# A change to a kernel

A Trainium2 kernel in Tile for eight cores. Each change is traced through the code before it is run; then its result is given, and at the end why.

## The inputs

From the reference program:

~~~python
D_MODEL = 1024
BATCH = 1
SEQ = 1024
DEPTH = 1
D_MIX = 2 * D_MODEL
D_SSM = D_MIX // 2
SSM_HEAD_DIM = 64
SSM_HEADS = D_SSM // SSM_HEAD_DIM
SSM_GROUPS = 2
SSM_HEADS_PER_GROUP = SSM_HEADS // SSM_GROUPS
D_STATE = 128
D_CONV = 5
CHUNK = 128
D_XBC = D_SSM + 2 * SSM_GROUPS * D_STATE
D_ATTN = D_MIX - D_SSM
ATTN_HEADS = 8
ATTN_HEAD_DIM = D_ATTN // ATTN_HEADS // 2
ATTN_V_DIM = 2 * ATTN_HEAD_DIM
Q_BLOCK = 128
D_IN_PROJ = D_SSM + D_XBC + 2 * SSM_HEADS + 4 * D_ATTN
ALPHA = (2.0 * DEPTH) ** 0.25
BETA = (8.0 * DEPTH) ** -0.25
LN_EPS = 1e-5
RMS_EPS = 1e-5
kernel_name = "hybrid_ssd_diffattn_deepnorm_encoder"
_first_inputs = setup_float32
_narrow_inputs = setup_float32
~~~

The reference program's inputs, by name, type and shape, before any split over the cores:

~~~text
x: bfloat16 [1, 1024, 1024]
ln_emb_g: bfloat16 [1024]
ln_emb_b: bfloat16 [1024]
w_in: bfloat16 [1, 1024, 6688]
conv_w: bfloat16 [1, 5, 1536]
conv_b: bfloat16 [1, 1536]
A_log_fwd: bfloat16 [1, 16]
A_log_bwd: bfloat16 [1, 16]
dt_bias_fwd: bfloat16 [1, 16]
dt_bias_bwd: bfloat16 [1, 16]
D_skip: bfloat16 [1, 16]
ssm_norm_g: bfloat16 [1, 1024]
lambda_q1: bfloat16 [1, 64]
lambda_k1: bfloat16 [1, 64]
lambda_q2: bfloat16 [1, 64]
lambda_k2: bfloat16 [1, 64]
subln_g: bfloat16 [1, 128]
w_out: bfloat16 [1, 2048, 1024]
ln_g: bfloat16 [1, 1024]
ln_b: bfloat16 [1, 1024]
~~~

## The kernel

This version passes the check below.

~~~python
import numpy as np
import ml_dtypes
import concourse.bass as bass
from concourse import mybir
from concourse.libnrt import PhysicalAddress, get_dma_mask_from_physical, logical_to_physical_core_id
AF = mybir.ActivationFunctionType
ALU = mybir.AluOpType
AX = mybir.AxisListType
BF = mybir.dt.bfloat16
F32 = mybir.dt.float32
ALLC = ("core_a", "core_b", "hbm")
GROUPS = [list(range(8))]
ALPHA = 2.0 ** 0.25
EPS = 1e-5
LAM_INIT = 0.8 - 0.6
GUARD = 3600.0
def input_shard_spec():
    return {
        "x": (None, ALLC, None),
        "A_log_fwd": (None, ALLC),
        "A_log_bwd": (None, ALLC),
        "dt_bias_fwd": (None, ALLC),
        "dt_bias_bwd": (None, ALLC),
        "D_skip": (None, ALLC),
    }
def _const_tables():
    pos = np.arange(1024)
    blk, off = pos // 128, pos % 128
    qrow = np.zeros((64, 1024), np.float32)
    for i in range(8):
        ind = (blk == i).astype(np.float32)
        qrow[i] = ind
        qrow[8 + i] = ind
        qrow[16 + i] = ind * off
    krow = np.zeros((8, 64, 1024), np.float32)
    dtile = np.zeros((8, 128, 128), np.float32)
    ar = np.arange(128)
    for h in range(8):
        slope = 2.0 ** -(h + 1)
        for i in range(8):
            s = np.sign(i - blk).astype(np.float32)
            krow[h, i] = -slope * s * 128 * (i - blk)
            krow[h, 8 + i] = slope * s * off
            krow[h, 16 + i] = -slope * s
        krow[h, 32:40] = 1.0
        dtile[h] = -slope * np.abs(ar[:, None] - ar[None, :])
    up = (ar[:, None] <= ar[None, :]).astype(np.float32)
    lo = (ar[:, None] >= ar[None, :]).astype(np.float32)
    misc = np.concatenate([np.eye(128, dtype=np.float32), up, lo, ((ar[:, None] % 32) == np.arange(8)[None, :]).astype(np.float32)], axis=1)
    b = ml_dtypes.bfloat16
    return qrow.astype(b), krow.astype(b), dtile.astype(b), misc.astype(b), np.concatenate([np.eye(128, dtype=np.float32), up, lo, np.ones((128, 128), np.float32)], axis=1)
def kernel(tc, ins, outs):
    nc = tc.nc
    out = outs[0]
    qrow_n, krow_n, dtile_n, misc_n, miscf_n = _const_tables()
    qrow_d = nc.inline_tensor(qrow_n, name="c_qrow")
    krow_d = nc.inline_tensor(krow_n, name="c_krow")
    dtile_d = nc.inline_tensor(dtile_n, name="c_dtile")
    misc_d = nc.inline_tensor(misc_n, name="c_misc")
    miscf_d = nc.inline_tensor(miscf_n, name="c_miscf")
    scr = nc.dram_tensor("scr_rows", [32, 128], F32)
    x, w_in, w_out = ins["x"], ins["w_in"], ins["w_out"]
    pid = nc.sync.partition_id()
    grp = pid // 4
    vpid = nc.vector.partition_id()
    import contextlib
    with contextlib.ExitStack() as st:
        pool = st.enter_context(tc.sbuf_pool(name="sb", bufs=1))
        wk = st.enter_context(tc.sbuf_pool(name="wk", bufs=2))
        pa = st.enter_context(tc.psum_pool(name="pa", bufs=2))
        pb = st.enter_context(tc.psum_pool(name="pb", bufs=4))
        st.enter_context(nc.allow_non_contiguous_dma(reason="column slices"))
        st.enter_context(nc.allow_low_precision(reason="bf16 kernel"))
        SHARE = {"res0": "xt", "xac": "pT1",  "xt": "xt", "E": "g8b", "sq2": "pT0", "us": "g2", "R0": "ga4", "R1": "ga5","R2":"ga6","R3":"ga7", "fin0": "pT1", "zt": "pT0", "fin1": "pT0", "hw": "g4a", "H0": "g4a", "H1": "wxs", "wbc": "g4b", "wqk": "g4c", "xe": "g4b", "usq": "g4c",
                 "bca": "g8", "rows": "g8", "dg": "g4d", "cbm": "g4d", "wtm": "g6", "yt": "g6", "cbr": "g4d", "xp": "g2", "u": "g2", "uT": "g2c", "xsT": "g2c", "yT": "g2c"}
        def T(name, shape, dt=BF):
            return pool.tile(shape, dt, name=name, tag=SHARE.get(name, name))
        def PA(dt=F32):
            return pa.tile([128, 1024], dt, name="psa", tag="A")
        def PB(shape, dt=F32):
            return pb.tile(shape, dt, name="psb", tag="B")
        ms = tc.manual_schedule()
        st.enter_context(ms)
        xt = T("xt", [128, 1024])
        nc.sync.dma_start(out=xt[:, 0:512], in_=x[0, :, 0:512])
        nc.scalar.dma_start(out=xt[:, 512:1024], in_=x[0, :, 512:1024])
        smr = T("smr", [64, 128])
        nc.scalar.dma_start(out=smr[0:8, :], in_=ins["ln_emb_g"][:].rearrange("(k p) -> k p", p=128))
        nc.scalar.dma_start(out=smr[8:16, :], in_=ins["ln_emb_b"][:].rearrange("(k p) -> k p", p=128))
        cmisc = T("cmisc", [128, 392])
        nc.scalar.dma_start(out=cmisc[:], in_=misc_d[:, :])
        ident, upm, lom = cmisc[:, 0:128], cmisc[:, 128:256], cmisc[:, 256:384]
        bmask = cmisc[:, 384:392]
        smc = T("smc", [32, 128])
        def wslice(col, n=128):
            return w_in[0, :, bass.ds(col, n)].rearrange("(k p) c -> p k c", p=128)
        wxs = T("wxs", [128, 8, 128])
        nc.sync.dma_start(out=wxs[:], in_=wslice(1024 + 128 * pid))
        wbc = T("wbc", [128, 8, 256])
        nc.sync.dma_start(out=wbc[:, :, 0:128], in_=wslice(2048 + 128 * grp))
        nc.sync.dma_start(out=wbc[:, :, 128:256], in_=wslice(2304 + 128 * grp))
        for j, col in enumerate((128 * pid, 1024 + 128 * grp, 1280 + 128 * grp)):
            nc.sync.dma_start(out=smc[5 * j:5 * j + 5, :], in_=ins["conv_w"][0, :, bass.ds(col, 128)])
            nc.sync.dma_start(out=smc[15 + j:16 + j, :], in_=ins["conv_b"][0:1, bass.ds(col, 128)])
        neghalf = T("neghalf", [128, 8], F32)
        nc.gpsimd.memset(neghalf[:], -0.5)
        zt = T("zt", [128, 512])
        nc.vector.memset(zt[:], 0.0)
        hTs = [T("hT%d" % q, [128, 10, 2, 128]) for q in range(4)]
        for q in range(4):
            nc.gpsimd.memset(hTs[q][:, 0, :, 126:128], 0.0)
            nc.gpsimd.memset(hTs[q][:, 9, :, 0:2], 0.0)
        va = T("va", [128, 8, 130])
        nc.gpsimd.memset(va[:, :, 128:130], 1.0)
        oq = T("oq", [128, 4])
        nc.gpsimd.memset(oq[:], 0.0)
        nc.gpsimd.memset(oq[:, 0:1], 1.0)
        nc.gpsimd.memset(oq[:, 3:4], 1.0)
        mx32 = T("mx32", [32, 32], F32)
        nc.gpsimd.memset(mx32[:], 0.0)
        xp = T("xp", [128, 1028])
        nc.gpsimd.memset(xp[:, 0:2], 0.0)
        nc.gpsimd.memset(xp[:, 1026:1028], 0.0)
        def rsqrt(dst, src, n, scale):
            tmp = wk.tile([128, n], F32, name="rs_t%d" % n)
            nc.vector.tensor_scalar(tmp[:], src, scale, EPS, op0=ALU.mult, op1=ALU.add)
            nc.gpsimd.tensor_tensor(dst, tmp[:], neghalf[:, 0:n], op=ALU.pow)
        st1 = T("st1", [128, 2, 6], F32)
        mv1 = T("mv1", [128, 2], F32)
        rs1 = T("rs1", [128, 1], F32)
        for i in range(2):
            nc.vector.bn_stats(st1[:, i, :], xt[:, i * 512:(i + 1) * 512])
        nc.vector.bn_aggr(mv1[:], st1[:].rearrange("p a b -> p (a b)"))
        rsqrt(rs1[:], mv1[:, 1:2], 1, 1.0)
        xn = T("xn", [128, 1024])
        hTr = [T("hTr%d" % q, [128, 2, 128]) for q in range(4)]
        pwm = PA()
        for i in range(10):
            nc.tensor.matmul(pwm[:, 0:512], lhsT=zt[:, 0:128], rhs=zt[:], start=True, stop=True)
        pgb = PA(BF)
        nc.tensor.transpose(pgb[:, 0:16], smr[0:16, :], ident[0:16, 0:16])
        gb = T("gb", [128, 16], F32)
        nc.scalar.copy(gb[:], pgb[:, 0:16])
        ptx = [PB([128, 256], BF) for q in range(4)]
        for s in range(2):
            nc.vector.tensor_scalar(xn[:, s * 512:(s + 1) * 512], xt[:, s * 512:(s + 1) * 512], mv1[:, 0:1], rs1[:], op0=ALU.subtract, op1=ALU.mult)
        for k in range(8):
            nc.tensor.transpose(ptx[k // 2][:, (k % 2) * 128:(k % 2) * 128 + 128], xn[:, k * 128:(k + 1) * 128], ident)
        for k in (0, 1, 4, 5):
            nc.vector.tensor_scalar(hTr[k // 2][:, k % 2, :], ptx[k // 2][:, (k % 2) * 128:(k % 2) * 128 + 128], gb[:, k:k + 1], gb[:, 8 + k:9 + k], op0=ALU.mult, op1=ALU.add)
        for k in (2, 3, 6, 7):
            nc.scalar.activation(hTr[k // 2][:, k % 2, :], ptx[k // 2][:, (k % 2) * 128:(k % 2) * 128 + 128], AF.Identity, bias=gb[:, 8 + k:9 + k], scale=gb[:, k:k + 1])
        nc.scalar.preload_act_table_set("silu_and_others")
        NCH = 4
        ch = [hTs[s][:, 1:9, :, :].rearrange("p r k t -> p r (k t)") for s in range(NCH)]
        with tc.collective(replica_groups=GROUPS, shared_outs=list(ch), sems=NCH) as cc:
            for s in range(NCH):
                n = cc.remote_dma_broadcast_einops(ch[s], hTr[s][:].rearrange("p k t -> p (k t)"), remote_sem=cc.sems[s], repeat="R p f -> S p R f")
                cc.wait_inc(cc.sems[s], n, acquire=[ch[s]])
        psm = PB([128, 64], BF)
        nc.tensor.transpose(psm[:, 0:18], smc[0:18, :], ident[0:18, 0:18])
        cwc = T("cwc", [128, 18], F32)
        nc.vector.tensor_copy(cwc[:], psm[:, 0:18])
        cwh = T("cwh", [128, 6], F32)
        nc.vector.tensor_scalar(cwh[:, 0:5], cwc[:, 0:5], 0.5, None, op0=ALU.mult)
        nc.vector.tensor_scalar(cwh[:, 5:6], cwc[:, 15:16], 0.5, None, op0=ALU.mult)
        wqk = T("wqk", [128, 8, 256])
        wtm = T("wtm", [128, 8, 384])
        wdt = T("wdt", [128, 8, 32])
        nc.gpsimd.tensor_copy(wdt[0:1, 0, 0:1], hTs[0][0:1, 1, 0, 0:1])
        dg = T("dg", [128, 3, 5, 128])
        for j in (1, 2):
            for k in range(5):
                nc.gpsimd.tensor_scalar(dg[:, j, k, :], ident, cwc[:, 5 * j + k:5 * j + k + 1], 1.0, op0=ALU.mult, op1=ALU.mult)
        nc.sync.dma_start(out=wdt[:], in_=w_in[0, :, 2560:2592].rearrange("(k p) c -> p k c", p=128))
        par = T("par", [128, 10])
        for j, n in enumerate(("A_log_fwd", "A_log_bwd", "dt_bias_fwd", "dt_bias_bwd", "D_skip")):
            nc.sync.dma_start(out=par[:, 2 * j:2 * j + 2], in_=ins[n][0:1, :].to_broadcast([128, 2]))
        nc.sync.dma_start(out=wqk[:, :, 0:128], in_=wslice(2592 + 128 * pid))
        cmf = T("cmf", [128, 512], F32)
        nc.sync.dma_start(out=cmf[:], in_=miscf_d[:, :])
        identf, upf, lof, onesf = (cmf[:, i * 128:(i + 1) * 128] for i in range(4))
        nc.sync.dma_start(out=wqk[:, :, 128:256], in_=wslice(3616 + 128 * pid))
        nc.sync.dma_start(out=wtm[:, :, 0:128], in_=wslice(5664 + 128 * pid))
        nc.sync.dma_start(out=wtm[:, :, 128:256], in_=wslice(0 + 128 * pid))
        nc.sync.dma_start(out=wtm[:, :, 256:384], in_=wslice(4640 + 128 * pid))
        qa = [T("qa0", [128, 1024]), T("qa1", [128, 1024])]
        ka = [T("ka0", [128, 1024]), T("ka1", [128, 1024])]
        nc.sync.dma_start(out=qa[0][64:128, :], in_=qrow_d[:, :])
        nc.sync.dma_start(out=qa[1][0:64, :], in_=qrow_d[:, :])
        kr = krow_d[bass.ds(pid, 1), :, :].rearrange("a p c -> (a p) c")
        nc.sync.dma_start(out=ka[0][64:128, :], in_=kr)
        nc.sync.dma_start(out=ka[1][0:64, :], in_=kr)
        dtile = T("dtile", [128, 128])
        nc.sync.dma_start(out=dtile[:], in_=dtile_d[bass.ds(pid, 1), :, :].rearrange("a p c -> (a p) c"))
        def hrhs(k, half):
            return hTs[k // 2][:, 1 + 4 * half:5 + 4 * half, k % 2, :]
        w4 = vpid % 4
        hw = T("hw", [128, 8, 260])
        wd4 = T("wd4", [128, 8, 4])
        psx = PA()
        psbc = [PB([128, 260]) for j in range(2)]
        psd = PB([128, 512])
        psdv = psd[:, 0:32].rearrange("p (t j) -> p t j", j=4)
        for s in range(4):
            ks = slice(2 * s, 2 * s + 2)
            for a in range(2):
                nc.vector.tensor_copy(hw[:, ks, 2 + a * 128:130 + a * 128], hTs[s][:, bass.ds(2 * w4 + 1 + a, 1), :, :].rearrange("p r k t -> p (r k) t"))
            nc.vector.tensor_copy(hw[:, ks, 0:2], hTs[s][:, bass.ds(2 * w4, 1), :, 126:128].rearrange("p r k t -> p (r k) t"))
            nc.vector.tensor_copy(hw[:, ks, 258:260], hTs[s][:, bass.ds(2 * w4 + 3, 1), :, 0:2].rearrange("p r k t -> p (r k) t"))
            for half in range(2):
                for k in range(2 * s, 2 * s + 2):
                    nc.tensor.matmul(psx[:, half * 512:(half + 1) * 512], lhsT=wxs[:, k, :], rhs=hrhs(k, half), start=(k == 0), stop=(k == 7))
            for j in range(2):
                for k in range(2 * s, 2 * s + 2):
                    nc.tensor.matmul(psbc[j][:], lhsT=wbc[:, k, j * 128:(j + 1) * 128], rhs=hw[:, k, :], start=(k == 0), stop=(k == 7))
        nc.vector.tensor_copy(wd4[:].rearrange("p k (d h) -> p k d h", d=2),
                              wdt[:].rearrange("p k (d h) -> p k d h", d=2)[:, :, :, bass.ds(2 * vpid, 2)])
        bcp = T("bcp", [128, 2, 260])
        for j in range(2):
            nc.vector.tensor_copy(bcp[:, j, :], psbc[j][:])
        nc.scalar.copy(xp[:, 2:514], psx[:, 0:512])
        nc.scalar.copy(xp[:, 514:1026], psx[:, 512:1024])
        for t in range(8):
            for k in range(8):
                nc.tensor.matmul(psdv[:, t, :], lhsT=hTs[k // 2][:, 1 + t, k % 2, :], rhs=wd4[:, k, :], start=(k == 0), stop=(k == 7))
        bco = T("bco", [128, 2, 256])
        bca = T("bca", [128, 8, 512])
        bcT = T("bcT", [128, 4, 2, 256])
        vgrp = vpid // 4
        def BT(c):
            return bcT[:, c // 2, 0, (c % 2) * 128:(c % 2) * 128 + 128]
        def CT(c):
            return bcT[:, c // 2, 1, (c % 2) * 128:(c % 2) * 128 + 128]
        xtm = T("xtm", [128, 8, 128])
        btm = T("btm", [128, 8, 128])
        xsT = T("xsT", [128, 1024])
        def bconv(j):
            ps = PB([128, 256])
            for k in range(5):
                nc.tensor.matmul(ps[:], lhsT=dg[:, 1 + j, k, :], rhs=bcp[:, j, k:k + 256], start=(k == 0), stop=(k == 4))
            nc.scalar.activation(bco[:, j, :], ps[:], AF.Silu, bias=cwc[:, 16 + j:17 + j])
        xac = T("xac", [128, 2, 1024], F32)
        def xconv(k):
            if k == 0:
                nc.vector.tensor_scalar(xac[:, 0, :], xp[:, 0:1024], cwh[:, 0:1], cwh[:, 5:6], op0=ALU.mult, op1=ALU.add)
            else:
                nc.vector.scalar_tensor_tensor(xac[:, 0, :], in0=xp[:, k:k + 1024], scalar=cwh[:, k:k + 1], in1=xac[:, 0, :], op0=ALU.mult, op1=ALU.add)
        def proj_half(ps, j, half, k0=0, k1=8):
            for k in range(k0, k1):
                nc.tensor.matmul(ps[:, half * 512:(half + 1) * 512], lhsT=wqk[:, k, j * 128:(j + 1) * 128], rhs=hrhs(k, half), start=(k == 0), stop=(k == 7))
        bconv(0)
        bconv(1)
        with tc.collective(replica_groups=GROUPS, shared_outs=[bca[:]], sems=1) as cc:
            (r,) = cc.sems
            n = cc.remote_dma_broadcast_einops(bca[:], bco[:].rearrange("p a b -> p (a b)"), remote_sem=r, repeat="R p f -> S p R f")
            cc.wait_inc(r, n, acquire=[bca[:]])
        dtx = T("dtx", [128, 4, 8], F32)
        nc.vector.tensor_tensor(dtx[:], psd[:, 0:32].rearrange("p (t j) -> p j t", j=4), par[:, 4:8].unsqueeze(2).to_broadcast([128, 4, 8]), op=ALU.add)
        dta_ = T("dtabs", [128, 32], F32)
        dtxf = dtx[:].rearrange("p a b -> p (a b)")
        nc.vector.scalar_tensor_tensor(dta_[:], in0=dtxf, scalar=-1.0, in1=dtxf, op0=ALU.mult, op1=ALU.max)
        nc.scalar.preload_act_table_set("natural_log_exp_and_others")
        aneg = T("aneg", [128, 4], F32)
        nc.scalar.activation(aneg[:], par[:, 0:4], AF.Exp)
        nc.scalar.activation(dta_[:], dta_[:], AF.Exp, scale=-1.0)
        nc.scalar.activation(dta_[:], dta_[:], AF.Ln, bias=1.0)
        xconv(0)
        xconv(1)
        xconv(2)
        nc.vector.tensor_scalar(aneg[:], aneg[:], -1.0, None, op0=ALU.mult)
        dt = T("dt", [128, 4, 8], F32)
        dtf = dt[:].rearrange("p a b -> p (a b)")
        nc.vector.scalar_tensor_tensor(dtf, in0=dtxf, scalar=0.0, in1=dta_[:], op0=ALU.max, op1=ALU.add)
        dtA = T("dtA", [128, 4, 8], F32)
        nc.vector.tensor_tensor(dtA[:], dt[:], aneg[:].unsqueeze(2).to_broadcast([128, 4, 8]), op=ALU.mult)
        dtAf = dtA[:].rearrange("p a b -> p (a b)")
        lnd = T("lnd", [128, 32], F32)
        nc.vector.tensor_scalar(lnd[:], dtf, 1e-30, None, op0=ALU.max)
        nc.scalar.activation(lnd[:], lnd[:], AF.Ln)
        psq = PA()
        proj_half(psq, 0, 0)
        proj_half(psq, 0, 1, 0, 2)
        ps = PB([128, 64])
        nc.tensor.matmul(ps[:, 0:16], lhsT=upf, rhs=dtAf[:, 0:16], start=True, stop=True)
        nc.tensor.matmul(ps[:, 16:32], lhsT=lof, rhs=dtAf[:, 16:32], start=True, stop=True)
        nc.tensor.matmul(ps[:, 32:64], lhsT=onesf, rhs=dtAf, start=True, stop=True)
        cs = T("cs", [128, 64], F32)
        nc.vector.tensor_copy(cs[:], ps[:])
        proj_half(psq, 0, 1, 2, 5)
        csT = PB([32, 128])
        nc.tensor.transpose(csT[:], cs[:, 0:32], identf)
        proj_half(psq, 0, 1, 5, 8)
        csr = T("csr", [32, 128], F32)
        nc.vector.tensor_copy(csr[:], csT[:])
        nc.sync.dma_start(out=scr[:, :], in_=csr[:])
        al = T("al", [128, 32], F32)
        nal = T("nal", [128, 32], F32)
        nc.vector.tensor_tensor(al[:], cs[:, 0:32], lnd[:], op=ALU.subtract)
        tmp32 = T("tmp32", [128, 32], F32)
        nc.vector.tensor_tensor(tmp32[:], cs[:, 32:64], al[:], op=ALU.subtract)
        ee = T("ee", [128, 96], F32)
        nc.scalar.activation(ee[:, 64:96], tmp32[:], AF.Exp)
        nc.scalar.activation(ee[:, 0:64], cs[:], AF.Exp)
        ee3 = ee[:].rearrange("p (a c) -> p a c", c=8)
        nc.scalar.preload_act_table_set("exp_and_others")
        nc.vector.tensor_scalar(nal[:], al[:], -1.0, None, op0=ALU.mult)
        xconv(3)
        xconv(4)
        sq2 = T("sq2", [128, 2, 1024])
        sqq, sqk = sq2[:, 0, :], sq2[:, 1, :]
        nc.scalar.mul(qa[0][0:64, :], psq[0:64, :], 0.125)
        nc.scalar.mul(qa[1][64:128, :], psq[64:128, :], 0.125)
        nc.scalar.activation(xac[:, 1, :], xac[:, 0, :], AF.Tanh)
        nc.scalar.activation(sqq, psq[:], AF.Square, scale=0.125)
        nc.vector.scalar_tensor_tensor(xsT[:], in0=xac[:, 1, :], scalar=1.0, in1=xac[:, 0, :], op0=ALU.add, op1=ALU.mult)
        psk = PA()
        proj_half(psk, 1, 0)
        proj_half(psk, 1, 1)
        R = [T("R%d" % j, [128, 8, 128], F32) for j in range(4)]
        scf = scr[:, :].rearrange("a b -> (a b)").unsqueeze(0)
        for j in range(4):
            nc.sync.dma_start(out=R[j][:].rearrange("p a b -> p (a b)"), in_=scf[:, j * 1024:(j + 1) * 1024].to_broadcast([128, 1024]))
        lqk = T("lqk", [128, 4, 64])
        for j, n in enumerate(("lambda_q1", "lambda_k1", "lambda_q2", "lambda_k2")):
            nc.sync.dma_start(out=lqk[:, j, :], in_=ins[n][0:1, :].to_broadcast([128, 64]))
        smg = T("smg", [16, 128])
        nc.sync.dma_start(out=smg[0:8, :], in_=ins["ssm_norm_g"][0, :].rearrange("(k p) -> k p", p=128))
        nc.sync.dma_start(out=smg[8:9, :], in_=ins["subln_g"][0:1, :])
        rows = T("rows", [128, 4, 1024])
        for j, n in enumerate(("ln_emb_g", "ln_emb_b")):
            nc.sync.dma_start(out=rows[:, j, :], in_=ins[n][:].unsqueeze(0).to_broadcast([128, 1024]))
        for j, n in enumerate(("ln_g", "ln_b")):
            nc.sync.dma_start(out=rows[:, 2 + j, :], in_=ins[n][0:1, :].to_broadcast([128, 1024]))
        wo = T("wo", [128, 16, 1024])
        for j in range(4):
            nc.sync.dma_start(out=wo[:, 4 * j:4 * j + 4, :], in_=w_out[0, 512 * j:512 * (j + 1), :].rearrange("(k p) c -> p k c", p=128))
        E = T("E", [128, 32, 128])
        mneg = T("mneg", [128, 2, 128], F32)
        for d, m in enumerate((upf, lof)):
            nc.gpsimd.tensor_scalar(mneg[:, d, :], m, 1e30, -1e30, op0=ALU.mult, op1=ALU.add)
        def RM(j4, eng):
            eng.tensor_tensor(R[j4][:], R[j4][:], mneg[:, j4 // 2, :].unsqueeze(1).to_broadcast([128, 8, 128]), op=ALU.add)
        def EE(j4):
            for jj in range(8 * j4, 8 * j4 + 8):
                nc.scalar.activation(E[:, jj, :], R[j4][:, jj % 8, :], AF.Exp, bias=nal[:, jj:jj + 1])
        xe = T("xe", [128, 8, 2, 128])
        x4 = xtm[:].rearrange("p c (h q) -> p c h q", h=2)
        xD = T("xD", [128, 8, 128])
        nc.scalar.activation(sqk, psk[:], AF.Square)
        nc.scalar.copy(ka[1][64:128, :], psk[64:128, :])
        nc.vector.tensor_copy(ka[0][0:64, :], psk[0:64, :])
        def EM(j4):
            nc.vector.tensor_tensor(E[:, 8 * j4:8 * j4 + 8, :], E[:, 8 * j4:8 * j4 + 8, :], cbr[:], op=ALU.mult)
        H = [T("H%d" % d, [128, 8, 128]) for d in range(2)]
        nc.gpsimd.memset(H[0][:, 0, :], 0.0)
        nc.gpsimd.memset(H[1][:, 7, :], 0.0)
        stps = [T("ss%d" % q, [128, 2, 256]) for q in range(4)]
        def ST(q):
            ps = PB([128, 2, 256])
            for c in range(2):
                nc.tensor.matmul(ps[:, c, :], lhsT=btm[:, 2 * q + c, :], rhs=xe[:, 2 * q + c, :, :].rearrange("p d f -> p (d f)"), start=True, stop=True)
            nc.scalar.copy(stps[q][:], ps[:])
        def HREC(k, d):
            src = (k - 1) if d == 0 else (8 - k)
            dst = k if d == 0 else (7 - k)
            eng = nc.vector
            for h in range(2):
                eng.scalar_tensor_tensor(
                    H[d][:, dst, h * 64:(h + 1) * 64], in0=H[d][:, src, h * 64:(h + 1) * 64],
                    scalar=ee3[:, 4 + 2 * d + h, src:src + 1],
                    in1=stps[src // 2][:, src % 2, d * 128 + h * 64:d * 128 + (h + 1) * 64], op0=ALU.mult, op1=ALU.add)
        gz = T("gz", [128, 8, 256])
        nlam = T("nlam", [128, 1], F32)
        fl = T("fl", [1, 1], mybir.dt.int32)
        mt = T("mt", [32, 32], F32)
        pst_ = {}
        th_ = [T("th%d" % i, [128, 256], F32) for i in range(2)]
        def TM(t):
            ps = PB([128, 384])
            for k in range(8):
                nc.tensor.matmul(ps[:], lhsT=hTs[k // 2][:, 1 + t, k % 2, :], rhs=wtm[:, k, :], start=(k == 0), stop=(k == 7))
            pst_[t] = ps
        def TME(t):
            ps = pst_[t]
            th = th_[t % 2]
            nc.scalar.activation(th[:], ps[:, 0:256], AF.Tanh, scale=0.5)
            nc.scalar.copy(va[:, t, 0:128], ps[:, 256:384])
            nc.vector.scalar_tensor_tensor(gz[:, t, :], in0=th[:], scalar=1.0, in1=ps[:, 0:256], op0=ALU.add, op1=ALU.mult)
        TM(0)
        psn = PB([128, 16])
        for t in range(8):
            nc.tensor.matmul(psn[:, t:t + 1], lhsT=sqq[:, t * 128:(t + 1) * 128], rhs=va[:, 0, 128:129], start=True, stop=True)
        for t in range(8):
            nc.tensor.matmul(psn[:, 8 + t:9 + t], lhsT=sqk[:, t * 128:(t + 1) * 128], rhs=va[:, 0, 128:129], start=True, stop=True)
        mx2 = T("mx2", [128, 2], F32)
        nc.vector.tensor_reduce(mx2[:], psn[:].rearrange("p (a t) -> p a t", a=2), axis=AX.X, op=ALU.max)
        ps = PB([128, 1024], BF)
        for c in range(8):
            nc.tensor.transpose(ps[:, c * 128:(c + 1) * 128], xsT[:, c * 128:(c + 1) * 128], ident)
        nc.vector.tensor_copy(xtm[:].rearrange("p c f -> p (c f)"), ps[:])
        for d in range(2):
            for h in range(2):
                s2 = ee3[:, 8 + 2 * d + h, :].unsqueeze(2).to_broadcast([128, 8, 64])
                nc.gpsimd.tensor_tensor(xe[:, :, d, h * 64:(h + 1) * 64], x4[:, :, h, :], s2, op=ALU.mult)
        nc.vector.tensor_copy(bcT[:].rearrange("p w a t -> p w (a t)"), bca[:, bass.ds(4 * vgrp, 4), :])
        RM(0, nc.vector)
        TME(0)
        TM(1)
        psm2 = PB([2, 128])
        nc.tensor.transpose(psm2[:], mx2[:], identf)
        nc.vector.tensor_reduce(mx32[0:2, 0:1], psm2[:], axis=AX.X, op=ALU.max)
        nc.vector.transpose(mt[:], mx32[:])
        nc.vector.tensor_scalar(fl[:], mt[0:1, 0:1], mt[0:1, 1:2], GUARD, op0=ALU.mult, op1=ALU.is_gt)
        TME(1)
        RM(1, nc.vector)
        EE(0)
        ps = PB([128, 1024], BF)
        for c in range(8):
            nc.tensor.transpose(ps[:, c * 128:(c + 1) * 128], BT(c), ident)
        nc.vector.tensor_copy(btm[:].rearrange("p c f -> p (c f)"), ps[:])
        cbr = T("cbr", [128, 8, 128])
        for q in range(2):
            ps = PB([128, 4, 128])
            for c in range(4):
                nc.tensor.matmul(ps[:, c, :], lhsT=BT(4 * q + c), rhs=CT(4 * q + c), start=True, stop=True)
            nc.scalar.copy(cbr[:, 4 * q:4 * q + 4, :], ps[:])
        TM(2)
        TME(2)
        rv = nc.values_load(fl[0:1, 0:1], engines=[mybir.EngineType.PE, mybir.EngineType.DVE], min_val=0, max_val=1, skip_runtime_bounds_check_because="flag is 0 or 1")
        mxc = T("mxc", [128, 128], F32)
        mrow = T("mrow", [128, 128])
        with tc.If(rv > 0):
            nc.vector.memset(mxc[:], 0.0)
            for r_, base in ((0, 96), (1, 32)):
                for i in range(8):
                    ps = PA()
                    for half in range(2):
                        nc.tensor.matmul(ps[:, half * 512:(half + 1) * 512], lhsT=qa[r_][:, i * 128:(i + 1) * 128], rhs=ka[r_][:, half * 512:(half + 1) * 512], start=True, stop=True)
                    nc.tensor.matmul(ps[:, i * 128:(i + 1) * 128], lhsT=ident, rhs=dtile[:], start=False, stop=True, skip_group_check=True)
                    nc.vector.tensor_reduce(mxc[:, base + i:base + i + 1], ps[:], axis=AX.X, op=ALU.max)
            ps = PB([128, 128])
            nc.tensor.transpose(ps[:], mxc[:], identf)
            nc.vector.tensor_scalar(mrow[:], ps[:], -1.0, None, op0=ALU.mult)
            for r_, base in ((0, 96), (1, 32)):
                nc.vector.tensor_tensor(qa[r_][base:base + 8, :].rearrange("p (b t) -> p b t", b=8),
                                        mrow[base:base + 8, :].unsqueeze(1).to_broadcast([8, 8, 128]),
                                        bmask[base:base + 8, :].unsqueeze(2).to_broadcast([8, 8, 128]), op=ALU.mult)
        pT = [T("pT%d" % h_, [128, 8, 2, 512]) for h_ in range(2)]
        def S(half, J):
            ps = PA()
            for r_ in range(2):
                o_ = ps[:, r_ * 512:(r_ + 1) * 512]
                nc.tensor.matmul(o_, lhsT=ka[r_][:, J * 128:(J + 1) * 128], rhs=qa[r_][:, half * 512:(half + 1) * 512], start=True, stop=True)
                if J // 4 == half:
                    jj = J % 4
                    nc.tensor.matmul(ps[:, r_ * 512 + jj * 128:r_ * 512 + (jj + 1) * 128], lhsT=ident, rhs=dtile[:], start=False, stop=True, skip_group_check=True)
            nc.scalar.activation(pT[half][:, J, :, :].rearrange("p a b -> p (a b)"), ps[:], AF.Exp)
        o_all = T("o_all", [128, 8, 128])
        ssq = T("ssq", [128, 8], F32)
        rs_o = T("rs_o", [128, 8], F32)
        ya = T("ya", [128, 8, 128])
        av_ = {}
        def AVM(i, r_):
            half, ii = i // 4, i % 4
            if r_ == 0:
                av_[i] = PB([128, 2, 256])
            ps = av_[i]
            for J in range(8):
                nc.tensor.matmul(ps[:, r_, 0:129], lhsT=pT[half][:, J, r_, ii * 128:(ii + 1) * 128], rhs=va[:, J, 0:129], start=(J == 0), stop=(J == 7))
        def AV(i):
            AVM(i, 0)
            AVM(i, 1)
            AVE(i)
        def AVE(i):
            ps = av_[i]
            rr = wk.tile([128, 2], F32, name="rr")
            nc.vector.reciprocal(rr[:], ps[:, :, 128])
            t1 = wk.tile([128, 128], F32, name="t1")
            if True:
                nc.vector.tensor_scalar(t1[:], ps[:, 1, 0:128], rr[:, 1:2], nlam[:], op0=ALU.mult, op1=ALU.mult)
            nc.vector.scalar_tensor_tensor(o_all[:, i, :], in0=ps[:, 0, 0:128], scalar=rr[:, 0:1], in1=t1[:], op0=ALU.mult, op1=ALU.add)
            sq = wk.tile([128, 128], BF, name="sq")
            nc.scalar.activation(sq[:], o_all[:, i, :], AF.Square, accum_out=ssq[:, i:i + 1])
        epsc = T("epsc", [128, 1], F32)
        nc.gpsimd.memset(epsc[:], EPS)
        def arsqrt(dst, src, scale):
            nc.scalar.activation(dst, src, AF.Ln, bias=epsc[:], scale=scale)
            nc.scalar.activation(dst, dst, AF.Exp, scale=-0.5)
        def YA(i0, i1):
            for i in range(i0, i1):
                nc.vector.scalar_tensor_tensor(ya[:, i, :], in0=o_all[:, i, :], scalar=rs_o[:, i:i + 1], in1=gz[:, i, 0:128], op0=ALU.mult, op1=ALU.mult)
        def YAP0(i0, i1):
            nc.gpsimd.tensor_tensor(ya[:, i0:i1, :], o_all[:, i0:i1, :], gz[:, i0:i1, 0:128], op=ALU.mult)
        def YAP1(i0, i1):
            for i in range(i0, i1):
                nc.gpsimd.tensor_scalar(ya[:, i, :], ya[:, i, :], rs_o[:, i:i + 1], 1.0, op0=ALU.mult, op1=ALU.mult)
        yt = T("yt", [128, 8, 2, 128])
        def YOFF(q):
            ps = PB([128, 2, 4, 64])
            for c in range(2):
                cc_ = 2 * q + c
                for d in range(2):
                    nc.tensor.matmul(ps[:, c, 2 * d:2 * d + 2, :].rearrange("p a b -> p (a b)"), lhsT=CT(cc_), rhs=H[d][:, cc_, :], start=True, stop=True)
            for c in range(2):
                cc_ = 2 * q + c
                nc.vector.tensor_tensor(yt[:, cc_, :, :].rearrange("p d (h f) -> p (d h) f", h=2), ps[:, c, :, :],
                                        ee3[:, 0:4, cc_].unsqueeze(2).to_broadcast([128, 4, 64]), op=ALU.mult)
        u = T("u", [128, 8, 128])
        def YD(q):
            ps = PB([128, 4, 128])
            sl = slice(4 * q, 4 * q + 4)
            nc.tensor.matmul(ps[:].rearrange("p c f -> p (c f)"), lhsT=ident, rhs=xD[:, sl, :].rearrange("p c f -> p (c f)"), start=True, stop=False, skip_group_check=True)
            for c in range(4):
                cc_ = 4 * q + c
                for d in range(2):
                    for h in range(2):
                        nc.tensor.matmul(ps[:, c, h * 64:(h + 1) * 64], lhsT=E[:, (2 * d + h) * 8 + cc_, :], rhs=xtm[:, cc_, h * 64:(h + 1) * 64], start=False, stop=False, skip_group_check=True)
            for d in range(2):
                nc.tensor.matmul(ps[:], lhsT=ident, rhs=yt[:, sl, d, :], start=False, stop=(d == 1), skip_group_check=True)
            nc.vector.tensor_tensor(u[:, sl, :], ps[:], gz[:, sl, 128:256], op=ALU.mult)
        hres = T("hres", [128, 1024], F32)
        usq = T("usq", [128, 8, 128])
        us = T("us", [128, 8, 128])
        S(0, 0)
        ST(0)
        ST(3)
        for h in range(2):
            nc.gpsimd.tensor_tensor(xD[:, :, h * 64:(h + 1) * 64], x4[:, :, h, :], par[:, 8 + h:9 + h].unsqueeze(2).to_broadcast([128, 8, 64]), op=ALU.mult)
        RM(2, nc.gpsimd)
        RM(3, nc.gpsimd)
        TM(3)
        TME(3)
        HREC(1, 0)
        HREC(1, 1)
        S(0, 1)
        ST(1)
        ST(2)
        EE(1)
        TM(4)
        TME(4)
        HREC(2, 0)
        HREC(2, 1)
        HREC(3, 0)
        HREC(3, 1)
        EM(0)
        S(0, 2)
        TM(5)
        TME(5)
        HREC(4, 0)
        HREC(4, 1)
        HREC(5, 0)
        HREC(5, 1)
        S(0, 3)
        EE(2)
        EM(1)
        TM(6)
        TME(6)
        HREC(6, 0)
        HREC(6, 1)
        HREC(7, 0)
        HREC(7, 1)
        S(0, 4)
        TM(7)
        TME(7)
        EE(3)
        EM(2)
        lm = T("lm", [128, 2, 64], F32)
        nc.vector.tensor_tensor(lm[:], lqk[:, 0:4:2, :], lqk[:, 1:4:2, :], op=ALU.mult)
        lsum = T("lsum", [128, 2], F32)
        nc.vector.tensor_reduce(lsum[:], lm[:], axis=AX.X, op=ALU.add)
        nc.scalar.activation(lsum[:], lsum[:], AF.Exp)
        nc.vector.tensor_tensor(nlam[:], lsum[:, 1:2], lsum[:, 0:1], op=ALU.subtract)
        nc.vector.tensor_scalar(nlam[:], nlam[:], -LAM_INIT, None, op0=ALU.add)
        psg = PB([128, 16], BF)
        nc.tensor.transpose(psg[:, 0:9], smg[0:9, :], ident[0:9, 0:9])
        gsf = T("gsf", [128, 9], F32)
        nc.vector.tensor_scalar(gsf[:, 0:8], psg[:, 0:8], 0.5, None, op0=ALU.mult)
        nc.vector.tensor_scalar(gsf[:, 8:9], psg[:, 8:9], 0.5 * (1.0 - LAM_INIT), None, op0=ALU.mult)
        S(0, 5)
        YOFF(0)
        YOFF(1)
        S(0, 6)
        YOFF(2)
        EM(3)
        S(0, 7)
        nc.scalar.preload_act_table_set("natural_log_exp_and_others")
        YOFF(3)
        nc.gpsimd.tensor_tensor(hres[:], xn[:], rows[:, 0, :], op=ALU.mult)
        nc.gpsimd.tensor_tensor(hres[:], hres[:], rows[:, 1, :], op=ALU.add)
        nc.gpsimd.tensor_scalar(hres[:], hres[:], ALPHA, 1.0, op0=ALU.mult, op1=ALU.mult)
        uT = T("uT", [128, 8, 128])
        uR = T("uR", [128, 8, 128])
        for J in range(8):
            S(1, J)
            AVM(J // 2, J % 2)
            if J == 0:
                YD(0)
            if J % 2:
                AVE(J // 2)
            if J == 1:
                YD(1)
            if J == 2:
                pst = PB([128, 1024], BF)
                for c in range(8):
                    nc.tensor.transpose(pst[:, c * 128:(c + 1) * 128], u[:, c, :], ident)
                nc.vector.tensor_copy(uT[:].rearrange("p c f -> p (c f)"), pst[:])
                with tc.collective(replica_groups=GROUPS, shared_outs=[uR[:]], sems=1) as cc:
                    (r,) = cc.sems
                    n = cc.remote_dma_broadcast_einops(uR[:], uT[:], remote_sem=r, rearrange="R p S f -> S p R f")
                    cc.wait_inc(r, n, acquire=[uR[:]])
            if J % 4 == 3:
                i = J // 2
                arsqrt(rs_o[:, i - 1:i + 1], ssq[:, i - 1:i + 1], 1.0 / 128)
                YAP0(i - 1, i + 1)
                YAP1(i - 1, i + 1)
            if J == 4:
                nc.gpsimd.tensor_tensor(usq[:], uR[:], uR[:], op=ALU.mult)
                for j in range(8):
                    nc.gpsimd.tensor_scalar(us[:, j, :], uR[:, j, :], gsf[:, j:j + 1], 1.0, op0=ALU.mult, op1=ALU.mult)
        psr = PB([128, 2])
        for g in range(2):
            for j in range(4):
                nc.tensor.matmul(psr[:, g:g + 1], lhsT=usq[:, 4 * g + j, :], rhs=va[:, 0, 128:129], start=(j == 0), stop=(j == 3))
        rs_u = T("rs_u", [128, 2], F32)
        arsqrt(rs_u[:], psr[:], 1.0 / 2048)
        psy = [PB([128, 512], BF) for q in range(2)]
        yT = T("yT", [128, 8, 128])
        for i in range(4, 8):
            AVM(i, 0)
            AVM(i, 1)
            AVE(i)
            if i == 5:
                arsqrt(rs_o[:, 4:6], ssq[:, 4:6], 1.0 / 128)
                YAP0(4, 6)
                YAP1(4, 6)
        arsqrt(rs_o[:, 6:8], ssq[:, 6:8], 1.0 / 128)
        for c in range(4):
            nc.tensor.transpose(psy[0][:, c * 128:(c + 1) * 128], ya[:, c, :], ident)
        YA(6, 8)
        nc.vector.tensor_scalar(yT[:, 0:4, :].rearrange("p c f -> p (c f)"), psy[0][:], gsf[:, 8:9], None, op0=ALU.mult)
        def SSMOUT(g):
            ps = PA()
            for hf in range(2):
                for j in range(4):
                    nc.tensor.matmul(ps[:, hf * 512:(hf + 1) * 512], lhsT=us[:, 4 * g + j, :], rhs=wo[:, 4 * g + j, hf * 512:(hf + 1) * 512], start=(j == 0), stop=(j == 3))
            return ps
        pg0 = SSMOUT(0)
        for c in range(4, 8):
            nc.tensor.transpose(psy[1][:, (c - 4) * 128:(c - 3) * 128], ya[:, c, :], ident)
        nc.vector.tensor_scalar(yT[:, 4:8, :].rearrange("p c f -> p (c f)"), psy[1][:], gsf[:, 8:9], None, op0=ALU.mult)
        yR = T("yR", [128, 8, 128])
        with tc.collective(replica_groups=GROUPS, shared_outs=[yR[:]], sems=1) as cc:
            (r,) = cc.sems
            n = cc.remote_dma_broadcast_einops(yR[:], yT[:], remote_sem=r, rearrange="R p S f -> S p R f")
            cc.wait_inc(r, n, acquire=[yR[:]])
        pg1 = SSMOUT(1)
        for g, ps in ((0, pg0), (1, pg1)):
            nc.vector.scalar_tensor_tensor(hres[:], in0=ps[:], scalar=rs_u[:, g:g + 1], in1=hres[:], op0=ALU.mult, op1=ALU.add)
        ps = PA()
        st2 = T("st2", [128, 2, 6], F32)
        for hf in range(2):
            for j in range(8):
                nc.tensor.matmul(ps[:, hf * 512:(hf + 1) * 512], lhsT=yR[:, j, :], rhs=wo[:, 8 + j, hf * 512:(hf + 1) * 512], start=(j == 0), stop=(j == 7))
            nc.vector.tensor_tensor(hres[:, hf * 512:(hf + 1) * 512], ps[:, hf * 512:(hf + 1) * 512], hres[:, hf * 512:(hf + 1) * 512], op=ALU.add)
            nc.vector.bn_stats(st2[:, hf, :], hres[:, hf * 512:(hf + 1) * 512])
        mv2 = T("mv2", [128, 2], F32)
        rs2 = T("rs2", [128, 1], F32)
        nc.vector.bn_aggr(mv2[:], st2[:].rearrange("p a b -> p (a b)"))
        arsqrt(rs2[:], mv2[:, 1:2], 1.0)
        res = [T("res%d" % h, [128, 512]) for h in range(2)]
        fin = [T("fin%d" % h, [128, 8, 512]) for h in range(2)]
        nb = T("nb", [128, 1], F32)
        g2, b2 = rows[:, 2, :], rows[:, 3, :]
        nc.vector.scalar_tensor_tensor(hres[:, 0:512], in0=hres[:, 0:512], scalar=mv2[:, 0:1], in1=g2[:, 0:512], op0=ALU.subtract, op1=ALU.mult)
        nc.vector.scalar_tensor_tensor(nb[:], in0=mv2[:, 0:1], scalar=-1.0, in1=rs2[:], op0=ALU.mult, op1=ALU.mult)
        nc.scalar.activation(res[1][:], hres[:, 512:1024], AF.Identity, bias=nb[:], scale=rs2[:])
        nc.vector.scalar_tensor_tensor(res[0][:], in0=hres[:, 0:512], scalar=rs2[:], in1=b2[:, 0:512], op0=ALU.mult, op1=ALU.add)
        nc.vector.tensor_tensor(res[1][:], res[1][:], g2[:, 512:1024], op=ALU.mult)
        nc.vector.tensor_tensor(res[1][:], res[1][:], b2[:, 512:1024], op=ALU.add)
        with tc.collective(replica_groups=GROUPS, shared_outs=[fin[0][:], fin[1][:]], sems=2) as cc:
            for arm in tc.SwitchCoreId([mybir.EngineType.Pool], n=128):
                rank = arm.logical % 8
                dst = logical_to_physical_core_id(arm.logical - rank, arm.node_id_4, trn_type="TRN2")
                pad = PhysicalAddress.from_phys(dst, node_id=arm.node_id_4)
                mask = get_dma_mask_from_physical(int(arm) % 128, dst)
                for h in range(2):
                    cc.remote_dma(fin[h][:, rank, :], res[h][:], remote_sem=cc.sems[h], pid=pad.pnc, routing_id=pad.rid, dma_engine_mask=mask)
                if rank == 0:
                    for h in range(2):
                        tot = 0
                        for r in range(8):
                            src = logical_to_physical_core_id(arm.logical + r, arm.node_id_4, trn_type="TRN2")
                            tot += get_dma_mask_from_physical(src, dst).bit_count()
                        cc.wait_inc(cc.sems[h], tot, acquire=[fin[h][:]])
        orr = out[0, :, :].rearrange("(t p) d -> p t d", p=128)
        with tc.If(pid == 0):
            for h in range(2):
                for t in range(2):
                    nc.sync.dma_start(out=orr[:, 4 * t:4 * t + 4, 512 * h:512 * (h + 1)], in_=fin[h][:, 4 * t:4 * t + 4, :])
~~~

## The check

Each version is built for the chip and then run in the instruction-level simulator with its race detector on. The run must end, and the outputs must be finite and agree with the reference within bounds. A version can fail by a data race, a semaphore race, a deadlock, NaN or inf, wrong values, a read of memory that it has not written, or a refusal by the build. The simulator fills memory that was never written with NaN and refuses most reads of bytes that still belong to an earlier tile. Tile gives a tile its slot at its first write; tiles of one tag take their slots in the order in which the code first writes them, while other ready work may be reordered; a deadlock over slots is found when the kernel is built.

## Change 1, to the kernel above

~~~diff
--- before.py
+++ after.py
@@ -71,7 +71,7 @@
         pb = st.enter_context(tc.psum_pool(name="pb", bufs=4))
         st.enter_context(nc.allow_non_contiguous_dma(reason="column slices"))
         st.enter_context(nc.allow_low_precision(reason="bf16 kernel"))
-        SHARE = {"res0": "xt", "xac": "pT1",  "xt": "xt", "E": "g8b", "sq2": "pT0", "us": "g2", "R0": "ga4", "R1": "ga5","R2":"ga6","R3":"ga7", "fin0": "pT1", "zt": "pT0", "fin1": "pT0", "hw": "g4a", "H0": "g4a", "H1": "wxs", "wbc": "g4b", "wqk": "g4c", "xe": "g4b", "usq": "g4c",
+        SHARE = {"res0": "xt", "xac": "pT0", "M": "wo",  "xt": "xt", "E": "g8b", "sq2": "pT1", "us": "g2", "R0": "ga4", "R1": "ga5","R2":"ga6","R3":"ga7", "fin0": "pT1", "zt": "pT0", "fin1": "pT0", "hw": "g4a", "H0": "g4a", "H1": "wxs", "wbc": "g4b", "wqk": "g4c", "xe": "g4b", "usq": "g4c",
                  "bca": "g8", "rows": "g8", "dg": "g4d", "cbm": "g4d", "wtm": "g6", "yt": "g6", "cbr": "g4d", "xp": "g2", "u": "g2", "uT": "g2c", "xsT": "g2c", "yT": "g2c"}
         def T(name, shape, dt=BF):
             return pool.tile(shape, dt, name=name, tag=SHARE.get(name, name))
@@ -146,6 +146,8 @@
             nc.vector.tensor_scalar(xn[:, s * 512:(s + 1) * 512], xt[:, s * 512:(s + 1) * 512], mv1[:, 0:1], rs1[:], op0=ALU.subtract, op1=ALU.mult)
         for k in range(8):
             nc.tensor.transpose(ptx[k // 2][:, (k % 2) * 128:(k % 2) * 128 + 128], xn[:, k * 128:(k + 1) * 128], ident)
+        for i in range(14):
+            nc.tensor.matmul(pwm[:, 0:512], lhsT=zt[:, 0:128], rhs=zt[:], start=True, stop=True)
         for k in (0, 1, 4, 5):
             nc.vector.tensor_scalar(hTr[k // 2][:, k % 2, :], ptx[k // 2][:, (k % 2) * 128:(k % 2) * 128 + 128], gb[:, k:k + 1], gb[:, 8 + k:9 + k], op0=ALU.mult, op1=ALU.add)
         for k in (2, 3, 6, 7):
@@ -313,6 +315,7 @@
         nc.scalar.mul(qa[1][64:128, :], psq[64:128, :], 0.125)
         nc.scalar.activation(xac[:, 1, :], xac[:, 0, :], AF.Tanh)
         nc.scalar.activation(sqq, psq[:], AF.Square, scale=0.125)
+        nc.vector.tensor_copy(bcT[:].rearrange("p w a t -> p w (a t)"), bca[:, bass.ds(4 * vgrp, 4), :])
         nc.vector.scalar_tensor_tensor(xsT[:], in0=xac[:, 1, :], scalar=1.0, in1=xac[:, 0, :], op0=ALU.add, op1=ALU.mult)
         psk = PA()
         proj_half(psk, 1, 0)
@@ -339,17 +342,20 @@
         mneg = T("mneg", [128, 2, 128], F32)
         for d, m in enumerate((upf, lof)):
             nc.gpsimd.tensor_scalar(mneg[:, d, :], m, 1e30, -1e30, op0=ALU.mult, op1=ALU.add)
-        def RM(j4, eng):
-            eng.tensor_tensor(R[j4][:], R[j4][:], mneg[:, j4 // 2, :].unsqueeze(1).to_broadcast([128, 8, 128]), op=ALU.add)
+        M = T("M", [128, 4, 8, 128], F32)
+        for j4 in range(4):
+            nc.gpsimd.tensor_tensor(M[:, j4], mneg[:, j4 // 2, :].unsqueeze(1).to_broadcast([128, 8, 128]),
+                                    nal[:, 8 * j4:8 * j4 + 8].unsqueeze(2).to_broadcast([128, 8, 128]), op=ALU.add)
+        def RM(j4):
+            nc.vector.tensor_tensor(R[j4][:], R[j4][:], M[:, j4], op=ALU.add)
         def EE(j4):
-            for jj in range(8 * j4, 8 * j4 + 8):
-                nc.scalar.activation(E[:, jj, :], R[j4][:, jj % 8, :], AF.Exp, bias=nal[:, jj:jj + 1])
+            nc.scalar.activation(E[:, 8 * j4:8 * j4 + 8, :], R[j4][:], AF.Exp)
         xe = T("xe", [128, 8, 2, 128])
         x4 = xtm[:].rearrange("p c (h q) -> p c h q", h=2)
         xD = T("xD", [128, 8, 128])
         nc.scalar.activation(sqk, psk[:], AF.Square)
         nc.scalar.copy(ka[1][64:128, :], psk[64:128, :])
-        nc.vector.tensor_copy(ka[0][0:64, :], psk[0:64, :])
+        nc.scalar.copy(ka[0][0:64, :], psk[0:64, :])
         def EM(j4):
             nc.vector.tensor_tensor(E[:, 8 * j4:8 * j4 + 8, :], E[:, 8 * j4:8 * j4 + 8, :], cbr[:], op=ALU.mult)
         H = [T("H%d" % d, [128, 8, 128]) for d in range(2)]
@@ -386,6 +392,9 @@
             th = th_[t % 2]
             nc.scalar.activation(th[:], ps[:, 0:256], AF.Tanh, scale=0.5)
             nc.scalar.copy(va[:, t, 0:128], ps[:, 256:384])
+        def TMG(t):
+            ps = pst_[t]
+            th = th_[t % 2]
             nc.vector.scalar_tensor_tensor(gz[:, t, :], in0=th[:], scalar=1.0, in1=ps[:, 0:256], op0=ALU.add, op1=ALU.mult)
         TM(0)
         psn = PB([128, 16])
@@ -403,9 +412,9 @@
             for h in range(2):
                 s2 = ee3[:, 8 + 2 * d + h, :].unsqueeze(2).to_broadcast([128, 8, 64])
                 nc.gpsimd.tensor_tensor(xe[:, :, d, h * 64:(h + 1) * 64], x4[:, :, h, :], s2, op=ALU.mult)
-        nc.vector.tensor_copy(bcT[:].rearrange("p w a t -> p w (a t)"), bca[:, bass.ds(4 * vgrp, 4), :])
-        RM(0, nc.vector)
+        RM(0)
         TME(0)
+        TMG(0)
         TM(1)
         psm2 = PB([2, 128])
         nc.tensor.transpose(psm2[:], mx2[:], identf)
@@ -413,18 +422,16 @@
         nc.vector.transpose(mt[:], mx32[:])
         nc.vector.tensor_scalar(fl[:], mt[0:1, 0:1], mt[0:1, 1:2], GUARD, op0=ALU.mult, op1=ALU.is_gt)
         TME(1)
-        RM(1, nc.vector)
-        EE(0)
-        ps = PB([128, 1024], BF)
+        psbt = PB([128, 1024], BF)
         for c in range(8):
-            nc.tensor.transpose(ps[:, c * 128:(c + 1) * 128], BT(c), ident)
-        nc.vector.tensor_copy(btm[:].rearrange("p c f -> p (c f)"), ps[:])
+            nc.tensor.transpose(psbt[:, c * 128:(c + 1) * 128], BT(c), ident)
         cbr = T("cbr", [128, 8, 128])
         for q in range(2):
             ps = PB([128, 4, 128])
             for c in range(4):
                 nc.tensor.matmul(ps[:, c, :], lhsT=BT(4 * q + c), rhs=CT(4 * q + c), start=True, stop=True)
             nc.scalar.copy(cbr[:, 4 * q:4 * q + 4, :], ps[:])
+        EE(0)
         TM(2)
         TME(2)
         rv = nc.values_load(fl[0:1, 0:1], engines=[mybir.EngineType.PE, mybir.EngineType.DVE], min_val=0, max_val=1, skip_runtime_bounds_check_because="flag is 0 or 1")
@@ -446,6 +453,10 @@
                 nc.vector.tensor_tensor(qa[r_][base:base + 8, :].rearrange("p (b t) -> p b t", b=8),
                                         mrow[base:base + 8, :].unsqueeze(1).to_broadcast([8, 8, 128]),
                                         bmask[base:base + 8, :].unsqueeze(2).to_broadcast([8, 8, 128]), op=ALU.mult)
+        nc.vector.tensor_copy(btm[:].rearrange("p c f -> p (c f)"), psbt[:])
+        TMG(1)
+        RM(1)
+        TMG(2)
         pT = [T("pT%d" % h_, [128, 8, 2, 512]) for h_ in range(2)]
         def S(half, J):
             ps = PA()
@@ -522,49 +533,53 @@
         hres = T("hres", [128, 1024], F32)
         usq = T("usq", [128, 8, 128])
         us = T("us", [128, 8, 128])
+        for h in range(2):
+            nc.gpsimd.tensor_tensor(xD[:, :, h * 64:(h + 1) * 64], x4[:, :, h, :], par[:, 8 + h:9 + h].unsqueeze(2).to_broadcast([128, 8, 64]), op=ALU.mult)
         S(0, 0)
+        TM(3)
+        TME(3)
+        TMG(3)
+        S(0, 1)
         ST(0)
         ST(3)
-        for h in range(2):
-            nc.gpsimd.tensor_tensor(xD[:, :, h * 64:(h + 1) * 64], x4[:, :, h, :], par[:, 8 + h:9 + h].unsqueeze(2).to_broadcast([128, 8, 64]), op=ALU.mult)
-        RM(2, nc.gpsimd)
-        RM(3, nc.gpsimd)
-        TM(3)
-        TME(3)
-        HREC(1, 0)
-        HREC(1, 1)
-        S(0, 1)
+        RM(2)
+        TM(4)
+        TME(4)
+        TMG(4)
         ST(1)
         ST(2)
         EE(1)
-        TM(4)
-        TME(4)
+        HREC(1, 0)
+        HREC(1, 1)
+        S(0, 2)
+        EM(0)
         HREC(2, 0)
         HREC(2, 1)
+        TM(5)
+        TME(5)
+        TMG(5)
+        EE(2)
         HREC(3, 0)
         HREC(3, 1)
-        EM(0)
-        S(0, 2)
-        TM(5)
-        TME(5)
+        RM(3)
         HREC(4, 0)
         HREC(4, 1)
+        S(0, 3)
+        TM(6)
+        TME(6)
+        TMG(6)
         HREC(5, 0)
         HREC(5, 1)
-        S(0, 3)
-        EE(2)
-        EM(1)
-        TM(6)
-        TME(6)
+        S(0, 4)
+        EE(3)
         HREC(6, 0)
         HREC(6, 1)
+        TM(7)
+        TME(7)
+        TMG(7)
         HREC(7, 0)
         HREC(7, 1)
-        S(0, 4)
-        TM(7)
-        TME(7)
-        EE(3)
-        EM(2)
+        EM(1)
         lm = T("lm", [128, 2, 64], F32)
         nc.vector.tensor_tensor(lm[:], lqk[:, 0:4:2, :], lqk[:, 1:4:2, :], op=ALU.mult)
         lsum = T("lsum", [128, 2], F32)
@@ -580,12 +595,13 @@
         S(0, 5)
         YOFF(0)
         YOFF(1)
+        EM(2)
         S(0, 6)
         YOFF(2)
-        EM(3)
+        YOFF(3)
         S(0, 7)
         nc.scalar.preload_act_table_set("natural_log_exp_and_others")
-        YOFF(3)
+        EM(3)
         nc.gpsimd.tensor_tensor(hres[:], xn[:], rows[:, 0, :], op=ALU.mult)
         nc.gpsimd.tensor_tensor(hres[:], hres[:], rows[:, 1, :], op=ALU.add)
         nc.gpsimd.tensor_scalar(hres[:], hres[:], ALPHA, 1.0, op0=ALU.mult, op1=ALU.mult)
~~~

### Trace

1. The hunks, in order.
- `SHARE`: `xac` moves from tag `pT1` to `pT0`, `sq2` from `pT0` to `pT1`. A new name `M` gets tag `wo`. The pool `sb` has `bufs=1`.
- 14 more matmuls from `zt` into `pwm` (pool `pa`, tag A), after the transposes of `xn`.
- The copy of `bca` into `bcT` moves up, before `xsT` is formed.
- `M` `[128, 4, 8, 128]` F32 is written on GpSimd from `mneg` and `nal`. `RM` adds `M` on VectorE, `EE` becomes one Exp without bias, and the `ka[0]` copy goes to ScalarE.
- `TME` is split into `TME` (ScalarE) and `TMG` (VectorE, `gz`).
- `psbt` replaces a `ps` of tag B. Its copy into `btm`, with `TMG(1)`, `RM(1)` and `TMG(2)`, follows the `tc.If`.
- The S/ST/TM/HREC/EE/EM/YOFF block is reordered.

2. Tag `pT0`. Writers in code order are `zt` (memset), `xac` (`xconv(0)`), `pT0` (`S(0, 0)`) and `fin1`. The last reads of `zt` are the 14 new matmuls, which precede `xconv(0)` in the code and depend on nothing that `xac` feeds. The last read of `xac` is the `xsT` line, ahead of `S(0, 0)`. `xac` takes 2*1024*4 = 8192 bytes and `pT0` takes 8*2*512*2 = 16384, so the slot size stays the same. This closes.

3. Tag `pT1`. Writers are `sq2` (`AF.Square` into `sqq`), then `pT1` (`S(1, 0)`), then `fin0`. The last reads of `sq2` are the `psn` matmuls with `lhsT=sqk[...]`, well before `S(1, 0)`. This closes too.

4. Tag A and the added matmuls. `pwm` and `pgb` take the two slots and `psx` is the third tile. `psx` needs a slot released by `pwm` after its 24 matmuls, or by `pgb` after the `gb` copy. The 14 matmuls read only `zt`, written by the memset, and each has `start=True`. Nothing reads `pwm`, so no value depends on it.

5. Tag `wo`. Which of its two tiles is written first? The unchanged lines before the hunk read:
`wo = T("wo", [128, 16, 1024])`
`nc.sync.dma_start(out=wo[:, 4 * j:4 * j + 4, :], in_=w_out[...]...)` for j = 0..3.
Then come `E = T(...)`, `mneg = T(...)`, the two `mneg` writes, and only after those the new
`M = T("M", [128, 4, 8, 128], F32)` and `nc.gpsimd.tensor_tensor(M[:, j4], ...)`.
The diff does not move the load: the hunk headers run -313/+315 and then -339/+342, so exactly the three lines shown as added lie before that point. First-write order in the tag is therefore `wo`, then `M`.

6. Sizes for that tag: `wo` takes 16*1024*2 = 32768 bytes per partition and `M` takes 4*8*128*4 = 16384. They share one slot of 32768 bytes; with `bufs=1` there is no second. `M` can be written only when `wo` has been released, that is, after its last reader.

7. Who reads `wo`? `SSMOUT(g)` does, with `rhs=wo[:, 4 * g + j, hf * 512:(hf + 1) * 512]`, and so does the last projection, with `rhs=wo[:, 8 + j, hf * 512:(hf + 1) * 512]`. Its operand `yR` comes from the last broadcast but one. Both are near the end of the kernel.

8. Do those readers depend on `M`? `RM(0)` reads `M[:, 0]` into `R[0]`. `EE(0)` reads `R[0]` and writes `E[:, 0:8, :]`. `EM(0)` multiplies `E` by `cbr`. `YD(0)` uses `lhsT=E[:, (2 * d + h) * 8 + cc_, :]` into `ps`, and from that comes `u`. `u` is transposed into `uT`, broadcast to `uR`, scaled into `us`, and `us` is the `lhsT` of `SSMOUT`.

9. The cycle is then: the write of `M` waits for the release of `wo`; the release waits for `SSMOUT` and the last matmuls; `SSMOUT` waits for `us`, `uR`, `uT`, `u`, `E`, `R[0]` and so for `M`. Could the scheduler break it by writing `M` first? Tiles of one tag are first written in code order, so `wo` keeps precedence. Neither `wo` nor `M` is a fresh tile each trip, so no later instance helps.

10. Could an early reader end the life of `wo` before `M`? No read of `wo` appears between its four DMAs and `SSMOUT`. The reads are also of the genuine weights, so the tile must stay live until then. The suspicion is confirmed as a circular wait.

11. Queue order makes it worse without being needed. The `M` writes stand on GpSimd ahead of the `xe` products, so `xe`, then `ST(q)` and `H`, would wait as well. The Trainium skill's PSUM page gives GpSimd's queue as strict FIFO.

12. Remaining places. `bcT` moved up: `bca` is complete through `cc.wait_inc(r, n, acquire=[bca[:]])` earlier in the code, and `vgrp` is defined before. The copy now precedes the first write of `rows` (tag `g8`), so the release of `bca` only comes sooner.

13. `M` in value: `mneg` is 0 or -1e30, and `nal` is written earlier by `nc.vector.tensor_scalar(nal[:], al[:], -1.0, ...)`. The sum `R + mneg + nal` equals the former argument of Exp with bias, up to fp32 rounding. Masked entries give Exp of about -1e30, which is 0. GpSimd reads only SBUF here, as required.

14. Tag B with four slots. Around the `tc.If`, `pst_[1]`, `psbt` and `pst_[2]` are alive, and the `ps` inside takes the fourth. While the two `cbr` tiles run, `pst_[1]` and `psbt` hold two and `psm2` is released by the `mx32` reduction. The number of live tiles is at most four.

15. `th_` alternates. `TME(2)` writes `th_[0]` after `TMG(0)`, and `TME(3)` writes `th_[1]` after `TMG(1)`. `TMG(2)` reads `th_[0]` before `TME(4)` overwrites it. Each `gz[:, t, :]` is written for t = 0..7 ahead of `YD` and `YA`.

16. `HREC(1, 0)` reads `stps[0]` from `ST(0)` and `HREC(1, 1)` reads `stps[3]` from `ST(3)`, both placed before. `HREC(3, 0)` needs `stps[1]`, written by `ST(1)`. `EM(j4)` follows `EE(j4)` for all four, and `EM(3)` precedes `YD(0)`. These hold.

17. Weighing. The one fault is the slot of tag `wo`: `wo` takes it first and holds it to the final projections, while `M` must be written in the same slot before those projections can have their operands. It holds on every schedule that respects first-write order, and it is met when the kernel is built, before any value is computed. The forecast is a deadlock over slots.

Verdict before the run: it deadlocks (chance of passing: 3 in 100).

### Result

The version deadlocked.

~~~text
concourse.bass_interp.DeadlockException: Deadlock detected!
Tile psb_641 (needed by I-642, InstMatmult from kernel.py::432) is waiting for a slot of tag 'B' of pool 'pb' (bufs=4); all of that tag's slots are held by psb_569, psb_615, psb_624, psb_631.
Tile M_545 (needed by I-546, InstTensorTensor from kernel.py::347) is waiting for a slot of tag 'wo' of pool 'sb' (bufs=1); all of that tag's slots are held by wo_536.
If the tiles on a line above must be live at the same time, raise bufs= for their tag or give some of them another tag.
Core 0, ins I-547, InstTensorTensor from kernel.py::347 deadlocked waiting for instruction I-546, InstTensorTensor from kernel.py::347 to start in instruction I-547
Core 0, ins I-548, InstTensorTensor from kernel.py::347 deadlocked waiting for instruction I-547, InstTensorTensor from kernel.py::347 to start in instruction I-548
Core 0, ins I-557, InstMemset from kernel.py::362 deadlocked waiting for instruction I-549, InstTensorTensor from kernel.py::347 to start in instruction I-557
Core 0, ins I-558, InstMemset from kernel.py::363 deadlocked waiting for instruction I-557, InstMemset from kernel.py::362 to start in instruction I-558
Core 0, ins I-607, InstTensorTensor from kernel.py::414 deadlocked waiting for instruction I-558, InstMemset from kernel.py::363 to start in instruction I-607
Core 0, ins I-608, InstTensorTensor from kernel.py::414 deadlocked waiting for instruction I-607, InstTensorTensor from kernel.py::414 to start in instruction I-608
Core 0, ins I-609, InstTensorTensor from kernel.py::414 deadlocked waiting for instruction I-608, InstTensorTensor from kernel.py::414 to start in instruction I-609
Core 0, ins I-611, InstTensorTensor from kernel.py::350 deadlocked waiting for instructio
~~~

## Trying a fix

Step 9 found it: `wo_536` holds tag 'wo', which `M_545` needs at line 347. `RM(0)` (line 350) waits behind it, so `psb_641` (line 432) starves too. The message is cut. The repair must load `wo` after the last read of `M`, `RM(3)`, keeping the shared slot.

~~~diff
--- before.py
+++ after.py
@@ -336,7 +336,4 @@
         for j, n in enumerate(("ln_g", "ln_b")):
             nc.sync.dma_start(out=rows[:, 2 + j, :], in_=ins[n][0:1, :].to_broadcast([128, 1024]))
-        wo = T("wo", [128, 16, 1024])
-        for j in range(4):
-            nc.sync.dma_start(out=wo[:, 4 * j:4 * j + 4, :], in_=w_out[0, 512 * j:512 * (j + 1), :].rearrange("(k p) c -> p k c", p=128))
         E = T("E", [128, 32, 128])
         mneg = T("mneg", [128, 2, 128], F32)
@@ -563,4 +560,7 @@
         HREC(3, 1)
         RM(3)
+        wo = T("wo", [128, 16, 1024])
+        for j in range(4):
+            nc.sync.dma_start(out=wo[:, 4 * j:4 * j + 4, :], in_=w_out[0, 512 * j:512 * (j + 1), :].rearrange("(k p) c -> p k c", p=128))
         HREC(4, 0)
         HREC(4, 1)
~~~

`M` now takes the slot first, `RM(3)` ends its life, and `wo` follows, ahead of `SSMOUT`. No read of `M` depends on `wo`, and the slot stays at 32768 bytes. With `RM(0)` running, `TMG(0)` and the reduction of `psm2` free two slots of tag B for the `cbr` tiles. The risk is a second fault in the reordered block, which the build never reached; counting its four slots again found none. Chance of passing: 88 in 100.

The patched version passed the check.

The passing run confirms that `M` and `wo` can share the slot in this order, and that four slots of tag `B` are enough once `RM(0)` can run; the patched version was not run on a chip. The patch cures the fault and keeps every other line of the change. It gives up the overlap of the `w_out` load with the work before `RM(3)`. Another place for the load is directly below the `M` writes, untested; there too the load would have to wait for `RM(3)` to release the slot.

## Why change 1 failed

The check's own rule decides the case: tiles of one tag are first written in code order, and with `bufs=1` the later one waits for the last reader of the earlier one. Before the change `wo` was the only tile of its tag, so its early load held a slot that nothing else wanted.

The build stops while the instructions are being ordered, so nothing of this version reaches a chip.

On a chip. The build stops while the instructions are being ordered, so no program exists and nothing reaches a chip.

The trace in hindsight. Step 5 found the first-write order, and steps 7 to 9 closed the cycle. One detail of step 7 is false, though the cycle does not turn on it: the broadcast that fills `yR` is the last broadcast, not the last but one, and only the `cc.remote_dma` sends into `fin` come after it.

Step 14's count of tag `B` assumes that VectorE advances past `RM(0)`. In the failed build it could not, so the first `cbr` tile found no slot; in the patched version it can, and the count of at most four holds with `bufs=4`. Step 11's GpSimd stall is confirmed: the first `xe` product waits behind the memsets of `H`, which wait behind the `M` writes.

The failed build could not test steps 13, 15 and 16. The patched version keeps the `M` sum, the `th_` alternation and the order of `HREC` and `EM`, and its outputs agree with the reference.

To carry over. When a new tile borrows the tag of an existing one with `bufs=1`, find which of the two the code writes first, and check that no use of that one depends on the other, through data or through the order of an engine's queue.
